# A change to a kernel

A Trainium2 kernel in raw Bass. Each change is traced through the code before it is run; then its result is given, and at the end why.

## The inputs

From the reference program:

~~~python
D_MODEL = 1024
BATCH = 1
SEQ = 512
DEPTH = 2
N_MIXERS = 2
EPS = 1e-6
NEG_INF = -1e30
HG_HEADS = 8
HG_DK = 128
HG_DV = D_MODEL // HG_HEADS
HG_CHUNK = 64
NSA_HEADS = 16
NSA_KV = 4
NSA_GROUP = NSA_HEADS // NSA_KV
NSA_HD = D_MODEL // NSA_HEADS
CMP_LEN = 32
CMP_STRIDE = 16
SEL_LEN = 64
SEL_TOPK = 16
WINDOW = 512
Q_BLOCK = 32
FORCED_SCORE = 1e4
D_FF = 2816
CONV_W = 3
DEPTH_2 = 1
FFN_RES_WEIGHT = 0.5
CONV_DIM = D_MODEL
CONV_K = 3
GLA_HEADS = 4
GLA_DK = D_MODEL // 2 // GLA_HEADS
GLA_DV = D_MODEL // GLA_HEADS
GLA_QK = GLA_HEADS * GLA_DK
GLA_V = GLA_HEADS * GLA_DV
GATE_RANK = 16
GATE_TAU = 16.0
CHUNK = 64
IN_SIZES = (CONV_DIM, CONV_DIM, CONV_DIM, GLA_QK, GLA_QK, GLA_V, GATE_RANK, GLA_V, D_MODEL, D_MODEL)
IN_COLS = sum(IN_SIZES)
SPLIT_POINTS = tuple(int(s) for s in np.cumsum(IN_SIZES)[:-1])
_drawn_inputs = setup_inputs
def setup_inputs(seed=0):
    out = dict(first_inputs(seed))
    for name, value in second_inputs(seed + 1).items():
        if name != "x":
            out[name + "_2"] = value
    return out
def setup_inputs(seed=0):
    import zlib
    import numpy as np
    out = dict(_drawn_inputs(seed))
    spreads = {}
    factors = {'norm_mix': 4.277,
     'norm_ffn': 4.864,
     'hg_gnorm': 8.0,
     'nsa_cmp_pe': 4.323,
     'ffn_conv_b': 7.454,
     'norm_ffn1_g_2': 5.104,
     'norm_mix_g_2': 2.9,
     'gate_b_2': 4.664,
     'gla_norm_g_2': 96.659,
     'norm_ffn2_g_2': 36.008,
     'final_norm_g_2': 20.286}
    for name, (base, spread) in spreads.items():
        noise = np.random.default_rng([zlib.crc32(name.encode()), seed]).standard_normal(out[name].shape)
        drawn = base * np.exp(spread * noise) if base else spread * noise
        out[name] = __import__('jax').numpy.asarray(drawn.astype(out[name].dtype))
    for name, factor in factors.items():
        out[name] = (out[name] * factor).astype(out[name].dtype)
    return out
~~~

## The kernel

This version passes the check below. Parts that the changes do not touch are left out, as marked.

~~~python
import numpy as np
import concourse.bass as bass
from concourse import mybir
from contextlib import ExitStack
ALU = mybir.AluOpType
ACT = mybir.ActivationFunctionType
F32 = mybir.dt.float32
F32R = mybir.dt.float32r
U32 = mybir.dt.uint32
AX = mybir.AxisListType
P = 128
T = 512
D = 1024
KT = D // P
FF = 2816
FT = FF // P
UNIT = 1024
# ... lines 18 to 20 left out
CHUNK = 64
NCHUNK = T // CHUNK
NSA_HEADS, NSA_GROUPS, HD = 16, 4, 64
CMP_LEN, CMP_STRIDE = 32, 16
NCMP = (T - CMP_LEN) // CMP_STRIDE + 1
NC2 = NCMP + NCMP % 2
MASKED = 1e30
KB = 1024
FULL = slice(0, T)
HALVES = (slice(0, T // 2), slice(T // 2, T))
COLS = {}
def _columns():
    at = 0
# ... lines 34 to 41 left out
NCOLS = _columns()
# ... lines 43 to 49 left out
    def up(self, *key):
        self.count += 1
        self.points[key] = self.count
        return self.sem
    def also(self, *key):
        self.points[key] = self.count
# ... lines 56 to 59 left out
class Queue:
    def __init__(self, eng):
        self.eng, self.seen = eng, {}
    def wait_ge(self, sem, value):
        if value > self.seen.get(sem.name, 0):
            self.seen[sem.name] = value
            self.eng.wait_ge(sem, value)
class Dry:
    def __getattr__(self, name):
        return self
    def __call__(self, *args, **kw):
# ... lines 71 to 77 stand in the diff
        return b
class Walk:
    def __init__(self):
        self.u, self.n, self.taken, self.sums = 0, 0, 0, []
class Head:
    pass
def stream_plan():
    ada = [[("a", "ada", (l, g, kp), UNIT) for g in range(12) for kp in range(4)] for l in range(2)]
    def fm(name, tiles):
        return [("w", name, (n,), UNIT) for n in tiles]
    def mix(main, extra):
        out, e = [], 0
        for i, u in enumerate(main):
            out.append(u)
            want = (i + 1) * len(extra) // len(main)
            out += extra[e:want]
            e = want
        return out
# ... lines 96 to 99 left out
    def up(name):
        return fm(name, [t for j in range(FT) for t in (j, FT + j)])
# ... lines 102 to 110 stand in the diff
    plan += up("up1") + down("down1")
    plan += up("bup1") + down("bdown1")
# ... lines 113 to 125 left out
OFF_Q = [0, 128, 384, 768]
NSA_STEPS = [(pair, half, 4 * (2 * (pair // 4) + half) + pair % 4) for pair in range(8) for half in range(2)]
K_CHUNKS = [(k0, min(8, FT - k0)) for k0 in range(0, FT, 8)]
def build(nc, dram):
    plan = stream_plan()
    units = [u for u, entry in enumerate(plan) if entry[0] == "w"]
    n_w = len(units)
    with ExitStack() as ctx:
# ... lines 134 to 136 left out
        def mark(name):
            m = Mark(sem(name))
            marks.append(m)
            return m
        filled = mark("psum_filled")
        weights_hi, weights_lo = mark("weights_hi"), mark("weights_lo")
        ada_added, mod_made = mark("ada_added"), mark("mod_made")
        constants, start_act, start_vec = mark("constants"), mark("start_act"), mark("start_vec")
# ... lines 145 to 159 left out
        h_hi = perm("h_hi", [P, KT, T], F32R)
        h_lo = perm("h_lo", [P, KT, T], F32R)
# ... lines 162 to 168 left out
        mod = perm("mod", [P, 2, 48], F32)
        gain = perm("gain", [P, KT], F32)
        ones = perm("ones", [P, P], F32)
        mean_d = perm("mean_d", [P, P], F32)
        ident = perm("ident", [P, P], F32)
        c_act = perm("c_act", [P, KT], F32)
        eps = cols[:, NCOLS:NCOLS + 1]
        table_probe = cols[:, NCOLS + 1:NCOLS + 2]
        lb = perm("lb", [P, 8], F32)
        one_m_lb = perm("one_m_lb", [P, 8], F32)
        arena = top[0]
        ends = [arena]
        def at(name, offset, shape, dt=F32):
            size = int(np.prod(shape[1:])) * 4
            ends.append(arena + offset + size)
            return nc.alloc_sbuf_tensor_at(name, shape, dt, offset=arena + offset)
        psum = [ctx.enter_context(nc.psum_tensor(f"bank{i}", [P, T], F32))[:, :] for i in range(8)]
        def col(name, i=0, n=1):
            a, _ = COLS[name]
            return cols[:, a + i:a + i + n]
        place, emptied = {}, {}
        def bank(*key):
            return psum[place.get(key, 0)]
# ... lines 192 to 198 left out
                return dram[name][index[0], :, index[1] * P:index[1] * P + n]
            return dram[name][index[0], index[1]]
# ... lines 201 to 208 stand in the diff
                self.act, self.vec, self.pool = mark(f"{tag}_act"), mark(f"{tag}_vec"), mark(f"{tag}_pool")
                o = [base]
                def take(name, shape, dt=F32):
                    size = int(np.prod(shape[1:])) * 4
                    t = at(f"{tag}_{name}", o[0], shape, dt)
                    o[0] += (size + 31) // 32 * 32
                    return t
# ... lines 216 to 225 left out
                self.rstd = take("rstd", [P, T])
                self.mask = take("mask", [P, 4 * CHUNK], U32)
# ... lines 228 to 240 stand in the diff
        first_rstd = at("first_rstd", 94 * KB, [P, T])
        nsa_o = at("nsa_o", 0, [P, 8, T])
# ... lines 243 to 256 left out
        def little(name, shape, dt=F32):
# ... lines 258 to 297 left out
        def stage(name, chunks, scale, norm, weight=None):
# ... lines 299 to 301 left out
        HG_OUT = stage("hg_out", [(0, KT)], lambda n: mod[:, 0, 16 + n:17 + n], 1)
# ... lines 303 to 311 left out
        def tensor_program(e):
# ... lines 313 to 322 stand in the diff
                return psum[b]
            def fold(keep=0):
                while len(walk.sums) > keep:
                    l, g, a = walk.sums.pop(0)
                    out = open_bank(S, "mod", l, g)
                    w.wait_ge(*ada_added(l, g, 3))
                    w.wait_ge(*constants("ones"))
                    for i in range(4):
                        m = e.matmul(out[:, i:i + 1], ada_acc[a][:, i * P:(i + 1) * P], ones[:, 0:1], start=True, stop=True)
                    m.then_inc(filled.up("mod", l, g), 1)
# ... lines 333 to 344 left out
            def take(*names):
                q = walk.taken
                follow(q + (len(names) if rest[0] is not None else 4))
                for i, n in enumerate(names):
                    assert plan[units[q + i]][1:3] == n, (plan[units[q + i]], n)
                walk.taken += len(names)
                return list(range(q, q + len(names)))
# ... lines 352 to 361 stand in the diff
                        hi, lo = w_hi[q % SPLIT_SLOTS], w_lo[q % SPLIT_SLOTS]
                        w.wait_ge(*weights_lo(q))
                        w.wait_ge(*ready(k))
# ... lines 365 to 370 left out
            def mean_of_squares(norm, half, which=0):
# ... lines 372 to 377 left out
                w.wait_ge(*norm_act("square", norm, KT - 1, which, half))
                e.matmul(out, mean_d[:, :], square_slots[which][(KT - 1) % 2][:, tokens], start=False,
                         stop=True).then_inc(filled.up("mean", norm, half, which), 1)
            def means(norm, half):
                if NORMS[norm][3]:
                    mean_of_squares(norm, half, 1)
# ... lines 384 to 390 stand in the diff
                    multiply(outs, qs, FULL, src, ready, 0, KT, True, True, names)
                elif rest[0] is not None:
# ... lines 393 to 397 left out
                    multiply(outs, qs, HALVES[1], (h_hi, h_lo), h_made(norm, 1), 0, KT, True, True, names)
                    filled.also("h_read", norm)
# ... lines 400 to 406 stand in the diff
                    q, = take((name, (group, kp)))
                    hi, lo = w_hi[q % SPLIT_SLOTS], w_lo[q % SPLIT_SLOTS]
                    w.wait_ge(*weights_lo(q))
                    for tok in range(4):
# ... lines 411 to 415 left out
                        for j in range(2):
                            k = 2 * kp + j
                            ws = slice(j * T, (j + 1) * T)
                            w.wait_ge(*norm_vec("h", norm, k, 0 if tok < 2 else 1))
# ... lines 420 to 422 left out
                        if kp == 3 or tok == 3:
                            m.then_inc(filled.up(name, group, tok) if kp == 3 else filled.up("part", q), 1)
# ... lines 425 to 436 stand in the diff
                        whole = k0 + nk == end
# ... lines 438 to 440 left out
                outs = [open_bank(G, s.name, n, half) for half in range(2)]
# ... lines 442 to 493 left out
            def output(s, h, d, v, v0):
# ... lines 495 to 499 left out
                for i in range(4):
                    e.matmul(out[:, i * P:(i + 1) * P], v[:, i, v0 + d * P:v0 + (d + 1) * P], sc[:, i, :], start=True, stop=False)
                    for c in range(max(2 * i, 1), 2 * i + 2):
                        cs = slice(c * CHUNK, (c + 1) * CHUNK)
# ... lines 504 to 508 left out
                    mean_of_squares(0, 2)
# ... lines 510 to 534 stand in the diff
            hi, lo = w_hi[q % SPLIT_SLOTS], w_lo[q % SPLIT_SLOTS]
            out = open_bank(G, "nsa_gate", 0)
            w.wait_ge(*weights_lo(q))
            for tok in range(4):
                c = slice(tok * P, (tok + 1) * P)
                for k in range(KT):
                    ws = slice(48 * k, 48 * k + 48)
                    to = out[:, 48 * tok:48 * tok + 48]
# ... lines 543 to 597 left out
                w.wait_ge(*nsa_vec("keys", tile))
# ... lines 599 to 725 left out
        def scalar_program(e):
# ... lines 727 to 739 left out
            def split_to(to):
                while walk.n < min(to, n_w):
                    step()
            def take(n=1):
                split_to(walk.taken + (n if rest[0] is not None else 4))
                walk.taken += n
# ... lines 746 to 841 left out
            def keys_copy(s, h):
                w.wait_ge(*filled(s.tag, "kst", h))
                e.activation(s.kst[:, :, :].rearrange("p a b -> p (a b)"), bank(s.tag, "kst", h),
                             ACT.Copy).then_inc(s.act.up("kst", h), 1)
                emptied[s.tag, "kst", h] = s.act("kst", h)
# ... lines 847 to 859 left out
            def attention_rms(s, h):
                w.wait_ge(*filled(s.tag, "mean", h))
                if h >= 1:
                    w.wait_ge(*s.vec("normed", h - 1))
                e.activation(s.rstd[:, :], bank(s.tag, "mean", h), ACT.Ln, bias=eps[:, 0:1]).then_inc(s.act.up("ln", h), 1)
                emptied[s.tag, "mean", h] = s.act("ln", h)
                w.wait_ge(*s.act("ln", h))
                e.activation(s.rstd[:, :], s.rstd[:, :], ACT.Exp, scale=-0.5).then_inc(s.act.up("rstd", h), 1)
# ... lines 868 to 872 left out
            for k in range(KT):
                if k >= 2:
                    w.wait_ge(*norm_pool("sum", 0, 0, k - 2))
                e.activation(square_slots[0][k % 2], x[:, k, :], ACT.Square).then_inc(norm_act.up("square", 0, k, 0, 2), 1)
# ... lines 877 to 880 left out
            for g in range(2):
                for kp in range(4):
# ... lines 883 to 938 stand in the diff
            for kp in range(4):
# ... lines 940 to 942 left out
            for tok in range(4):
                src = bank("nsa_v", 0, tok).rearrange("p (g d) -> p g d", d=HD)
# ... lines 945 to 959 left out
                        e.activation(k2[rows, par, br, 0, :], src, ACT.Copy).then_inc(nsa_act.up("keys", tile, par, rows.start), 1)
# ... lines 961 to 1163 left out
        def vector_program(e):
# ... lines 1165 to 1167 left out
            def fold(keep=0):
                while len(walk.sums) > keep:
                    l, g = walk.sums.pop(0)
                    w.wait_ge(*filled("mod", l, g))
                    w.wait_ge(cols_landed, 16)
                    e.tensor_tensor(mod[:, l, 4 * g:4 * g + 4], bank("mod", l, g)[:, 0:4], col("ada_b", 48 * l + 4 * g, 4),
                                    ALU.add).then_inc(mod_made.up(l, g), 1)
                    emptied["mod", l, g] = mod_made(l, g)
# ... lines 1176 to 1200 left out
                            e.tensor_scalar(acc, ws, c_act[:, 0:1], None, ALU.mult).then_inc(ada_added.up(l, g, kp, "first"), 1)
# ... lines 1202 to 1213 left out
            def split_to(to):
                while walk.n < min(to, n_w):
                    step()
            def take(n=1):
                split_to(walk.taken + (n if rest[0] is not None else 4))
                walk.taken += n
# ... lines 1220 to 1246 left out
                e.tensor_tensor(r, r1, bank("mean", norm, half, 1)[:, 0:T // 2], ALU.mult).then_inc(norm_vec.up("var1", norm, half), 1)
# ... lines 1248 to 1356 left out
            def mask_scores(s, h):
                sc = s.sc[h % s.n_sc]
                w.wait_ge(*filled(s.tag, "scores", h))
                w.wait_ge(*s.pool("sc_zero"))
                if h >= s.n_sc:
                    w.wait_ge(*filled(s.tag, "o", h - s.n_sc, s.dv // P - 1))
                for i in range(2):
                    half = slice(64 * i, 64 * i + 64)
                    m, src = (a[half, 0:4 * CHUNK].rearrange("p (c t) -> p c t", t=CHUNK) for a in (s.mask, bank(s.tag, "scores", h)))
                    e.copy_predicated(sc[half, :, half], m, src).then_inc(s.vec.up("masked" if i else "masked0", h), 1)
                emptied[s.tag, "scores", h] = s.vec("masked", h)
            def running_sum(s, h, out, logs):
                w.wait_ge(*s.pool("const"))
                e.tensor_tensor_scan(out, s.reset[:, :], logs, 0.0, ALU.mult, ALU.add).then_inc(s.vec.up("sum", h), 1)
# ... lines 1371 to 1384 left out
            def weigh(s, h, q, k):
                nb = s.nb
                kd, qd, qi, dec = s.kd[h % 2], s.qd[h % 2], s.qi[h % 2], s.dec[h % 2]
                ends_ = qi[:, :].rearrange("p (c s) -> p c s", s=CHUNK)[:, :, CHUNK - 1:CHUNK]
                w.wait_ge(*s.act("qi", h))
                if h >= 2:
# ... lines 1391 to 1400 stand in the diff
                w.wait_ge(*s.act("q", h))
                e.tensor_tensor(qd[:, :], qd[:, :], q, ALU.mult).then_inc(s.vec.up("qd", h), 1)
            def state_chain(s, h):
                dv = s.dv
                per = 2 * (T // dv)
                st, dec = s.st, s.dec[h % 2]
# ... lines 1407 to 1423 left out
            def mask_made(s):
                m = s.mask[:, :]
                w.wait_ge(*s.pool("mask"))
                e.tensor_copy(m.rearrange("p (c t) -> p c t", t=CHUNK), s.sc[0][:, :, 0:CHUNK]).then_inc(s.vec.up("mask"), 1)
            w.wait_ge(cols_landed, 16)
            e.tensor_tensor(lb[:, :], col("hg_lb", 0, 8), col("hg_lb", 8, 8), ALU.subtract).then_inc(start_vec.up("lb"), 1)
            w.wait_ge(*start_act("lb"))
            e.tensor_scalar(one_m_lb[:, :], lb[:, :], -1.0, 1.0, ALU.mult, ALU.add).then_inc(start_vec.up("one_m_lb"), 1)
            while walk.u < 17:
# ... lines 1433 to 1487 stand in the diff
                take()
# ... lines 1489 to 1491 left out
            for tok in range(4):
                src = bank("nsa_v", 0, tok).rearrange("p (g d) -> p g d", d=HD)
# ... lines 1494 to 1503 left out
                w.wait_ge(*nsa_act("keys", tile, 1, 64))
# ... lines 1505 to 1508 left out
                                        ALU.subtract).then_inc(nsa_vec.up("keys", tile), 1)
# ... lines 1510 to 1600 left out
                        e.tensor_scalar(dst, dst, sums[late % 2][:, 1, i:i + 1], None, ALU.mult).then_inc(nsa_vec.up("gated", late), 1)
# ... lines 1602 to 1625 left out
                e.tensor_tensor(no_lo[:, i, :], nsa_o[:, i, :], no_hi[:, i, :].bitcast(F32), ALU.subtract).then_inc(nsa_vec.up("split", i), 1)
# ... lines 1627 to 1668 left out
                e.tensor_scalar(t, t, 1.0 / 16.0, None, ALU.mult).then_inc(gla.vec.up("log", h), 1)
# ... lines 1670 to 1680 left out
                    e.tensor_tensor(o, o, gla_r[(2 * h + i) % 4][:, :], ALU.mult).then_inc(gla.vec.up("gated", 2 * h + i), 1)
# ... lines 1682 to 1715 left out
                e.tensor_tensor(g_lo[:, i, :], gla_o[:, i, :], g_hi[:, i, :].bitcast(F32), ALU.subtract).then_inc(gla.vec.up("split", i), 1)
# ... lines 1717 to 1733 left out
        def gpsimd_program(e):
# ... lines 1735 to 1743 left out
                            e.tensor_scalar(ssum, slot, 1.0, None, ALU.mult).then_inc(norm_pool.up("sum", norm, which, 0), 1)
                        else:
                            w.wait_ge(*norm_pool("sum", norm, which, k - 1))
                            e.tensor_tensor(ssum, ssum, slot, ALU.add).then_inc(norm_pool.up("sum", norm, which, k), 1)
# ... lines 1748 to 1764 left out
            def exponents(s, h, b):
# ... lines 1766 to 1771 left out
                e.tensor_tensor(ks[:, :].rearrange("p (c s) -> p c s", s=CHUNK),
                                chunks[:, :, CHUNK - 1:CHUNK].to_broadcast([P, NCHUNK, CHUNK]), chunks,
                                ALU.subtract).then_inc(s.pool.up("ks_diff", h), 1)
                if nb > 1:
                    w.wait_ge(*s.vec("kd_diff", h))
                    e.affine_select(out=kd[:, :, :, :], in_=kd[:, :, :, :], compare_op=ALU.is_ge, fill=-1.0e4, base=bs - 1,
                                    pattern=[[0, NCHUNK], [bs, nb], [-1, CHUNK]],
                                    channel_multiplier=0).then_inc(s.pool.up("kd_masked", h), 1)
# ... lines 1780 to 1786 stand in the diff
                w.wait_ge(*s.vec("dec", h))
                e.tensor_tensor(qi, qi, q, ALU.mult).then_inc(s.pool.up("qi", h), 1)
# ... lines 1789 to 1792 left out
            e.memset(ones[:, :], 1.0).then_inc(constants.up("ones"), 1)
            w.wait_ge(*constants("ones"))
# ... lines 1795 to 1804 stand in the diff
            e.iota(dist[:, :], pattern=[[-1, T]], base=384, channel_multiplier=1,
                   allow_small_or_imprecise_dtypes=True).then_inc(nsa_pool.up("iota"), 1)
            w.wait_ge(*nsa_pool("iota"))
            e.affine_select(out=dist[:, :], in_=dist[:, :], compare_op=ALU.is_ge, fill=MASKED, base=384, pattern=[[-1, T]],
                            channel_multiplier=1).then_inc(nsa_pool.up("dist"), 1)
# ... lines 1810 to 1830 left out
                    e.tensor_scalar(bias_h[n % 2][:, :], dist[:, :], -slope / scale, None, ALU.mult).then_inc(nsa_pool.up("bias", n), 1)
# ... lines 1832 to 1835 left out
                        e.tensor_scalar(dst, dst, sums[late % 2][:, 2, i:i + 1], None, ALU.mult).then_inc(nsa_pool.up("gated", late), 1)
# ... lines 1837 to 1909 left out
    hg, nsa, b_in = a["hg_w_in"][0], a["nsa_w_in"][0], a["w_in_2"][0]
# ... lines 1911 to 1928 left out
    ada = a["ada_w"].reshape(2, 4, 2, P, 12, T).transpose(0, 4, 1, 3, 2, 5)
# ... lines 1930 to 1933 left out
        "hg_q": _tiles(hg[:, 0:D]), "hg_f": _tiles(hg[:, D:2 * D]), "hg_v": _wide(hg[:, 2 * D:3 * D]),
        "hg_g": _tiles(hg[:, 3 * D:4 * D]), "hg_out": _tiles(a["hg_w_out"][0]),
# ... lines 1936 to 1958 left out
~~~

## The check

Each version is built for the chip and then run in the instruction-level simulator with its race detector on. The run must end, and the outputs must be finite and agree with the reference within bounds. A version can fail by a data race, a semaphore race, a deadlock, NaN or inf, wrong values, a read of memory that it has not written, or a refusal by the build. The simulator fills memory that was never written with NaN and refuses most reads of bytes that still belong to an earlier tile.

## Change 1, to the kernel above

~~~diff
--- before.py
+++ after.py
@@ -71,7 +71,7 @@
         return self
 class Ring:
     def __init__(self, banks):
-        self.banks, self.at, self.holder = banks, 0, {}
+        self.banks, self.at = banks, 0
     def next(self):
         b = self.banks[self.at % len(self.banks)]
         self.at += 1
@@ -102,9 +102,9 @@
     heads = [u for h in range(8) for name in ("hg_f", "hg_q", "hg_g") for u in fm(name, [h])]
     values = tm("hg_v", range(2))
     plan = ada[0][:15] + values[:1] + ada[0][15:16] + values[1:4]
-    plan += mix(values[4:] + heads, ada[0][16:]) + fm("hg_out", range(8))
+    plan += mix(values[4:], ada[0][16:22]) + mix(heads, ada[0][22:40]) + fm("hg_out", range(8))
     ffn0 = up("up0") + down("down0")
-    plan += mix(ffn0[:-8], ada[1]) + ffn0[-8:]
+    plan += mix(ffn0[:-8], ada[0][40:] + ada[1]) + ffn0[-8:]
     plan += tm("nsa_v", range(1)) + [("w", "nsa_gate", (0,), 8 * 48)]
     plan += fm("nsa_kv", (0, 1, 2, 3, 4, 6)) + fm("nsa_q", range(4)) + fm("nsa_kv", (5, 7)) + fm("nsa_q", range(4, 8))
     plan += fm("nsa_out", range(8))
@@ -201,8 +201,28 @@
         square_slots = ((hh32[:, 6, :], hh32[:, 7, :]), (hh32[:, 2, :], hh32[:, 3, :]))
         square_sums = (hh32[:, 5, :], hh32[:, 4, :])
         rstd = hl32[:, 7, :]
-        hg_o = at("hg_o", 0, [P, 8, T])
-        hg_v = at("hg_v_tm", 16 * KB, [P, 4, D])
+        hg_act, hg_vec, hg_pool = mark("hg_act"), mark("hg_vec"), mark("hg_pool")
+        HG_SQUARES = (16, 32, 64)
+        hg_at = [0]
+        def hg_take(name, shape, dt=F32):
+            t = at(f"hg_{name}", hg_at[0], shape, dt)
+            hg_at[0] += (int(np.prod(shape[1:])) * 4 + 31) // 32 * 32
+            return t
+        on_hi, on_lo = hg_take("on_hi", [P, 8, T], F32R), hg_take("on_lo", [P, 8, T], F32R)
+        hg_v = hg_take("v_tm", [P, 4, D])
+        hg_e = hg_take("e", [P, 8, T])
+        hg_kq = hg_take("kq", [P, 2, T])
+        hg_b, hg_f = hg_take("b", [P, T]), hg_take("f", [P, T])
+        hg_sq, hg_rstd, hg_ot = hg_take("sq", [P, T]), hg_take("rstd", [P, T]), hg_take("ot", [P, T])
+        hg_g = [hg_take(f"g{i}", [P, T]) for i in range(2)]
+        hg_kst, hg_sc, hg_st = hg_take("kst", [P, 4, P]), hg_take("sc", [P, 4, P]), hg_take("st", [P, 3, P])
+        hg_dec = [hg_take(f"dec{i}", [P, 4]) for i in range(2)]
+        hg_mask, hg_reset = hg_take("mask", [P, T], U32), hg_take("reset", [P, T])
+        hg_mean = hg_take("mean", [P, P])
+        hg_ks, hg_qi = hg_e[:, 5, :], [hg_e[:, 6 + i, :] for i in range(2)]
+        def halves_of(t, first, second, span):
+            n = int(np.prod(t.shape[1:]))
+            return bass.AP(tensor=t, offset=first, ap=[[n, P], [span, T // span], [second - first + span // 2, 2], [1, span // 2]])
         class Gated:
             def __init__(self, tag, base, dv, block):
                 self.tag, self.dv, self.block, self.nb = tag, dv, block, CHUNK // block
@@ -228,13 +248,6 @@
                 self.mean = take("mean", [P, P])
                 self.reset = take("reset", [P, T])
                 self.end = o[0]
-        hg = Gated("hg", 32 * KB, P, 16)
-        hg_b = [at(f"hg_b{i}", hg.end + 2 * KB * i, [P, T]) for i in range(2)]
-        hg_k = [at(f"hg_k{i}", hg.end + 2 * KB * (2 + i), [P, T]) for i in range(2)]
-        hg_q = at("hg_q", hg.end + 8 * KB, [P, T])
-        hg_g = [at(f"hg_g{i}", hg.end + 2 * KB * (5 + i), [P, T]) for i in range(3)]
-        on_hi = at("hg_on_hi", 16 * KB, [P, 8, T], F32R)
-        on_lo = at("hg_on_lo", 32 * KB, [P, 8, T], F32R)
         mid_hi = at("mid_hi", 0, [P, FT, T], F32R)
         mid_lo = at("mid_lo", 44 * KB, [P, FT, T], F32R)
         act_sb = [at(f"act{i}", (88 + 2 * i) * KB, [P, T]) for i in range(3)]
@@ -313,10 +326,11 @@
             w = Queue(e)
             walk = Walk()
             G, S, O = Ring(range(4)), Ring(range(4, 7)), Ring([7])
+            holder = {}
             rest = [None]
             def open_bank(ring, *key):
                 b = ring.next()
-                before, ring.holder[b] = ring.holder.get(b), key
+                before, holder[b] = holder.get(b), key
                 place[key] = b
                 if before in emptied:
                     w.wait_ge(*emptied[before])
@@ -352,10 +366,10 @@
             def follow_ahead(n):
                 for _ in range(2):
                     follow(min(walk.n + 1, walk.taken - n + 4))
-            def multiply(outs, qs, tokens, src, ready, k0, nk, first, last, keys, between=None):
+            def multiply(outs, qs, tokens, src, ready, k0, nk, first, last, keys, between=None, w0=0):
                 for i in range(nk):
                     k = k0 + i
-                    ws = slice(i * P, (i + 1) * P)
+                    ws = slice((w0 + i) * P, (w0 + i + 1) * P)
                     if between is not None and i == between[0]:
                         between[1]()
                     for out, q, key in zip(outs, qs, keys):
@@ -384,7 +398,7 @@
                 mean_of_squares(norm, half, 0)
             def h_made(norm, half):
                 return lambda k: norm_vec("h", norm, k, half)
-            def products(norm, names, src=None, ready=None):
+            def products(norm, names, src=None, ready=None, folds=True):
                 qs = take(*((n, (i,)) for n, i in names))
                 outs = [open_bank(G, n, i) for n, i in names]
                 if src is not None:
@@ -400,7 +414,8 @@
                 else:
                     multiply(outs, qs, FULL, (h_hi, h_lo), h_made(norm, 1), 0, KT, True, True, names)
                     filled.also("h_read", norm)
-                fold()
+                if folds:
+                    fold()
             def token_products(norm, name, group):
                 outs = [open_bank(G, name, group, tok) for tok in range(4)]
                 for kp in range(4):
@@ -425,12 +440,12 @@
                     filled.also("unit", q)
                     filled.also("h_read", norm)
                     fold()
-            def add_to_x(s, src, ready):
+            def add_to_x(s, src, ready, begin=0):
                 n_chunks = len(s.chunks)
                 end = s.chunks[-1][0] + s.chunks[-1][1]
                 def unit(n, *chunks):
                     return take(*((s.name, (n, k0) if n_chunks > 1 else (n,)) for k0, nk in chunks))
-                for n in range(KT - 1):
+                for n in range(begin, KT - 1):
                     out = open_bank(G, s.name, n)
                     for k0, nk in s.chunks:
                         q, = unit(n, (k0, nk))
@@ -510,25 +525,89 @@
             fold()
             for g in range(2):
                 token_products(0, "hg_v", g)
-            for h in range(10):
-                if 1 <= h < 9:
-                    scores(hg, h - 1)
-                if h < 8:
-                    products(0, [("hg_f", h)])
+            HG, HS = Ring(range(3)), Ring(range(3, 7))
+            def hg_product(name, h, folds=False):
+                q, = take((name, (h,)))
+                out = open_bank(HG, name, h)
+                multiply([out], [q], FULL, (h_hi, h_lo), h_made(0, 1), 0, KT, True, True, [(name, h)])
+                filled.also("h_read", 0)
+                if folds:
+                    fold()
+            def hg_scores(h):
+                out = open_bank(HS, "hg_scores", h)
+                w.wait_ge(*hg_vec("weighed", h))
+                for c in range(4):
+                    cs = slice(c * P, (c + 1) * P)
+                    e.matmul(out[:, cs], hg_e[:, 0, cs], hg_e[:, 1, cs], start=True, stop=True)
+                for c in range(4):
+                    for i, half in reversed(list(enumerate(HG_SQUARES))):
+                        for a in range(0, P, 2 * half):
+                            keys = slice(c * P + a, c * P + a + half)
+                            queries = slice(c * P + a + half, c * P + a + 2 * half)
+                            m = e.matmul(out[a:a + half, queries], hg_e[:, 2 + i, keys], hg_e[:, 2 + i, queries], start=True, stop=True)
+                m.then_inc(filled.up("hg_scores", h), 1)
+                out = open_bank(HS, "hg_kst", h)
+                w.wait_ge(*constants("ident"))
+                for c in range(4):
+                    cs = slice(c * P, (c + 1) * P)
+                    m = e.transpose(out[:, cs], hg_ks[:, cs], ident[:, :])
+                m.then_inc(filled.up("hg_kst", h), 1)
+            def hg_states(h):
+                out = open_bank(HS, "hg_states", h)
+                w.wait_ge(*hg_act("kst", h))
+                w.wait_ge(*hg_act("v", 1, 3))
+                for c in range(3):
+                    m = e.matmul(out[:, c * P:(c + 1) * P], hg_kst[:, c, :], hg_v[:, c, h * P:(h + 1) * P], start=True, stop=True)
+                m.then_inc(filled.up("hg_states", h), 1)
+            def hg_output(h):
+                out = open_bank(O, "hg_o", h)
+                w.wait_ge(*hg_vec("masked", h))
+                w.wait_ge(*hg_vec("states", h))
+                for c in range(4):
+                    cs = slice(c * P, (c + 1) * P)
+                    m = e.matmul(out[:, cs], hg_v[:, c, h * P:(h + 1) * P], hg_sc[:, c, :], start=True, stop=c == 0)
+                    if c > 0:
+                        m = e.matmul(out[:, cs], hg_st[:, c - 1, :], hg_qi[h % 2][:, cs], start=False, stop=True)
+                m.then_inc(filled.up("hg_o", h), 1)
+            def hg_mean_of_squares(h):
+                out = open_bank(HS, "hg_mean", h)
+                w.wait_ge(*hg_act("square", h))
+                w.wait_ge(*hg_pool("const"))
+                e.matmul(out, hg_mean[:, :], hg_sq[:, :], start=True, stop=True).then_inc(filled.up("hg_mean", h), 1)
+            for h in range(8):
+                hg_product("hg_f", h, folds=True)
                 if h >= 2:
-                    out = open_bank(S, "hg", "mean", h - 2)
-                    w.wait_ge(*hg.act("square", h - 2))
-                    w.wait_ge(*hg.pool("const"))
-                    e.matmul(out, hg.mean[:, :], hg.sq[0][:, :], start=True, stop=True).then_inc(filled.up("hg", "mean", h - 2), 1)
-                if 1 <= h < 9:
-                    states(hg, h - 1, hg_v, (h - 1) * P, hg.act("v", 1, 3))
-                if h < 8:
-                    products(0, [("hg_q", h)])
-                if 1 <= h < 9:
-                    output(hg, h - 1, 0, hg_v, (h - 1) * P)
-                if h < 8:
-                    products(0, [("hg_g", h)])
-            add_to_x(HG_OUT, (on_hi, on_lo), lambda k: hg.vec("split", k))
+                    hg_mean_of_squares(h - 2)
+                if h >= 1:
+                    hg_scores(h - 1)
+                hg_product("hg_q", h)
+                if h >= 1:
+                    hg_states(h - 1)
+                hg_product("hg_g", h)
+                if h >= 1:
+                    hg_output(h - 1)
+            qs = take(*(("hg_out", (n,)) for n in range(4)))
+            outs = [open_bank(G, "hg_out", n) for n in range(3)]
+            def out_part(n, k0, nk):
+                last = k0 + nk == KT
+                multiply([outs[n]], [qs[n]], FULL, (on_hi, on_lo), lambda k: hg_vec("split", k), k0, nk, k0 == 0, last,
+                         [("hg_out", n) if last else ("part", qs[n], k0)], w0=k0)
+            out_part(0, 0, 6)
+            fold()
+            hg_mean_of_squares(6)
+            hg_scores(7)
+            out_part(1, 0, 6)
+            hg_states(7)
+            out_part(2, 0, 6)
+            hg_output(7)
+            outs.append(open_bank(G, "hg_out", 3))
+            out_part(3, 0, 6)
+            hg_mean_of_squares(7)
+            for n in range(4):
+                out_part(n, 6, 1)
+            for n in range(4):
+                out_part(n, 7, 1)
+            add_to_x(HG_OUT, (on_hi, on_lo), lambda k: hg_vec("split", k), begin=4)
             ffn(0)
             token_products(2, "nsa_v", 0)
             q, = take(("nsa_gate", (0,)))
@@ -883,56 +962,82 @@
                     take()
                 for tok in range(4):
                     w.wait_ge(*filled("hg_v", g, tok))
-                    e.activation(hg_v[:, tok, g * T:(g + 1) * T], bank("hg_v", g, tok), ACT.Copy).then_inc(hg.act.up("v", g, tok), 1)
-                    emptied["hg_v", g, tok] = hg.act("v", g, tok)
+                    e.activation(hg_v[:, tok, g * T:(g + 1) * T], bank("hg_v", g, tok), ACT.Copy).then_inc(hg_act.up("v", g, tok), 1)
+                    emptied["hg_v", g, tok] = hg_act("v", g, tok)
             for h in range(10):
-                late = h - 1
-                if 0 <= late < 8:
-                    keys_copy(hg, late)
+                late, older = h - 1, h - 2
                 if h < 8:
                     take()
-                    k = hg_k[h % 2][:, :]
-                    s = hg.sq[1][:, :]
+                elif h == 8:
+                    split_to(walk.taken + 4)
+                if 0 <= late < 8:
+                    w.wait_ge(*filled("hg_g", late))
+                    if late >= 2:
+                        w.wait_ge(*hg_vec("split", late - 2))
+                    e.activation(hg_g[late % 2][:, :], bank("hg_g", late), ACT.Sigmoid).then_inc(hg_act.up("g", late), 1)
+                if h < 8:
+                    f = hg_f[:, :]
                     w.wait_ge(*filled("hg_f", h))
                     if h >= 1:
-                        w.wait_ge(*hg.vec("sum", h - 1))
-                    e.activation(s, bank("hg_f", h), ACT.Sigmoid).then_inc(hg.act.up("f", h), 1)
+                        w.wait_ge(*hg_vec("sum", h - 1))
+                    e.activation(f, bank("hg_f", h), ACT.Sigmoid).then_inc(hg_act.up("f", h), 1)
+                    if h >= 1:
+                        w.wait_ge(*hg_vec("weighed", h - 1))
+                    e.activation(hg_kq[:, 0, :], bank("hg_f", h), ACT.Sigmoid, scale=-1.0).then_inc(hg_act.up("k", h), 1)
+                    emptied["hg_f", h] = hg_act("k", h)
+                    w.wait_ge(*hg_act("f", h))
+                    w.wait_ge(*start_vec("one_m_lb"))
+                    e.activation(f, f, ACT.Ln, scale=one_m_lb[:, h:h + 1], bias=lb[:, h:h + 1]).then_inc(hg_act.up("log", h), 1)
+                if older >= 0:
+                    r = hg_rstd[:, :]
+                    w.wait_ge(*filled("hg_mean", older))
+                    if older >= 1:
+                        w.wait_ge(*hg_vec("normed", older - 1))
+                    e.activation(r, bank("hg_mean", older), ACT.Ln, bias=eps[:, 0:1]).then_inc(hg_act.up("ln", older), 1)
+                    emptied["hg_mean", older] = hg_act("ln", older)
+                    w.wait_ge(*hg_act("ln", older))
+                    e.activation(r, r, ACT.Exp, scale=-0.5).then_inc(hg_act.up("rstd", older), 1)
+                if 0 <= late < 8:
+                    w.wait_ge(*filled("hg_kst", late))
+                    if late >= 1:
+                        w.wait_ge(*filled("hg_states", late - 1))
+                    e.activation(hg_kst[:, :, :].rearrange("p a b -> p (a b)"), bank("hg_kst", late),
+                                 ACT.Copy).then_inc(hg_act.up("kst", late), 1)
+                    emptied["hg_kst", late] = hg_act("kst", late)
+                if h < 8:
+                    b = hg_b[:, :]
+                    take()
+                    w.wait_ge(*hg_vec("sum", h))
+                    if h >= 1:
+                        w.wait_ge(*filled("hg_kst", h - 1))
+                    for c in range(4):
+                        cs, end = slice(c * P, (c + 1) * P), (c + 1) * P
+                        e.activation(hg_ks[:, cs], b[:, cs], ACT.Exp, scale=-1.0, bias=b[:, end - 1:end]).then_inc(hg_act.up("ks", h), 1)
                     if h >= 2:
-                        w.wait_ge(*hg.vec("kd", h - 2))
-                        w.wait_ge(*hg.pool("ks", h - 2))
-                    e.activation(k, bank("hg_f", h), ACT.Sigmoid, scale=-1.0).then_inc(hg.act.up("k", h), 1)
-                    emptied["hg_f", h] = hg.act("k", h)
-                if 0 <= late < 8:
-                    w.wait_ge(*filled("hg_g", late))
-                    if late >= 3:
-                        w.wait_ge(*hg.vec("gated", late - 3))
-                    e.activation(hg_g[late % 3][:, :], bank("hg_g", late), ACT.Sigmoid).then_inc(hg.act.up("g", late), 1)
-                if h < 8:
-                    w.wait_ge(*hg.act("f", h))
-                    w.wait_ge(*start_vec("one_m_lb"))
-                    e.activation(s, s, ACT.Ln, scale=one_m_lb[:, h:h + 1], bias=lb[:, h:h + 1]).then_inc(hg.act.up("log", h), 1)
-                if h >= 2:
-                    attention_rms(hg, h - 2)
+                        w.wait_ge(*filled("hg_o", h - 2))
+                    e.activation(hg_dec[h % 2][:, :].unsqueeze(2), b.rearrange("p (c s) -> p c s", s=P)[:, :, P - 1:P],
+                                 ACT.Exp).then_inc(hg_act.up("dec", h), 1)
+                    e.activation(hg_qi[h % 2], b, ACT.Exp).then_inc(hg_act.up("qi", h), 1)
+                    diagonal, squares = (hg_e[:, i:j, :].rearrange("p a s -> p (a s)") for i, j in ((0, 2), (2, 5)))
+                    w.wait_ge(*hg_vec("diagonal", h))
+                    e.activation(diagonal, diagonal, ACT.Exp).then_inc(hg_act.up("diagonal", h), 1)
+                    w.wait_ge(*filled("hg_q", h))
+                    if h >= 1:
+                        w.wait_ge(*hg_vec("weighed", h - 1))
+                    e.activation(hg_kq[:, 1, :], bank("hg_q", h), ACT.Identity, scale=one_m_lb[:, h:h + 1]).then_inc(hg_act.up("q", h), 1)
+                    emptied["hg_q", h] = hg_act("q", h)
+                    w.wait_ge(*hg_vec("squares", h))
+                    e.activation(squares, squares, ACT.Exp).then_inc(hg_act.up("squares", h), 1)
+                if older >= 0:
+                    w.wait_ge(*hg_vec("gated", older))
+                    e.activation(on_hi[:, older, :], hg_g[older % 2][:, :], ACT.Copy).then_inc(hg_act.up("split", older), 1)
                 if h < 8:
                     take()
-                    w.wait_ge(*filled("hg_q", h))
-                    if h >= 1:
-                        w.wait_ge(*hg.vec("qd", h - 1))
-                        w.wait_ge(*hg.pool("qi", h - 1))
-                    e.activation(hg_q[:, :], bank("hg_q", h), ACT.Copy).then_inc(hg.act.up("q", h), 1)
-                    emptied["hg_q", h] = hg.act("q", h)
-                    exponentials(hg, h, hg_b[h % 2][:, :])
                 if 0 <= late < 8:
-                    w.wait_ge(*filled("hg", "o", late, 0))
+                    w.wait_ge(*filled("hg_o", late))
                     if late >= 1:
-                        w.wait_ge(*filled("hg", "mean", late - 1))
-                    e.activation(hg.sq[0][:, :], bank("hg", "o", late, 0), ACT.Square).then_inc(hg.act.up("square", late), 1)
-                if h < 8:
-                    take()
-            w.wait_ge(*filled("hg", "o", 7, 0))
-            for h in range(8):
-                w.wait_ge(*hg.vec("gated", h))
-                e.activation(on_hi[:, h, :], hg_o[:, h, :], ACT.Copy).then_inc(hg.act.up("split", h), 1)
+                        w.wait_ge(*filled("hg_mean", late - 1))
+                    e.activation(hg_sq[:, :], bank("hg_o", late), ACT.Square).then_inc(hg_act.up("square", late), 1)
             load_table(ACT.Ln)
             add_to_x(HG_OUT)
             ffn(0)
@@ -1391,10 +1496,7 @@
                     w.wait_ge(*s.vec("states", h - 2))
                 e.tensor_copy(dec[:, :].unsqueeze(2), ends_).then_inc(s.vec.up("dec", h), 1)
                 w.wait_ge(*s.act("kd", h))
-                if s is hg:
-                    w.wait_ge(*s.vec("k", h))
-                else:
-                    w.wait_ge(*s.act("k", h))
+                w.wait_ge(*s.act("k", h))
                 k4 = k.rearrange("p (c s) -> p c s", s=CHUNK).unsqueeze(2).to_broadcast([P, NCHUNK, nb, CHUNK])
                 e.tensor_tensor(kd[:, :, :, :], kd[:, :, :, :], k4, ALU.mult).then_inc(s.vec.up("kd", h), 1)
                 w.wait_ge(*s.act("qd", h))
@@ -1433,55 +1535,102 @@
                 step()
             fold()
             norm_tiles(0, range(KT), 2, norm_gain(0), during=(1, 3, 5))
-            mask_made(hg)
+            w.wait_ge(*hg_pool("mask"))
+            e.tensor_copy(hg_mask[:, :], hg_sc[:, :, :].rearrange("p c t -> p (c t)")).then_inc(hg_vec.up("mask"), 1)
             for g in range(2):
                 for kp in range(4):
                     take()
                     fold()
             for h in range(10):
                 late, older = h - 1, h - 2
-                if 0 <= late < 8:
-                    mask_scores(hg, late)
                 if h < 8:
                     take()
+                elif h == 8:
+                    split_to(walk.taken + 4)
+                if 0 <= late < 8:
+                    g = hg_g[late % 2][:, :]
+                    w.wait_ge(*hg_act("g", late))
+                    e.tensor_tensor(g, g, bank("hg_g", late), ALU.mult).then_inc(hg_vec.up("g", late), 1)
+                    emptied["hg_g", late] = hg_vec("g", late)
+                if h < 8:
+                    w.wait_ge(*hg_act("log", h))
+                    w.wait_ge(*hg_pool("const"))
+                    if h >= 1:
+                        w.wait_ge(*hg_act("qi", h - 1))
+                        w.wait_ge(*hg_vec("squares", h - 1))
+                    e.tensor_tensor_scan(hg_b[:, :], hg_reset[:, :], hg_f[:, :], 0.0, ALU.mult, ALU.add).then_inc(hg_vec.up("sum", h), 1)
+                if 0 <= late < 8:
+                    w.wait_ge(*filled("hg_scores", late))
+                    w.wait_ge(*hg_pool("sc_zero"))
+                    if late >= 1:
+                        w.wait_ge(*filled("hg_o", late - 1))
+                    e.copy_predicated(hg_sc[:, :, :].rearrange("p c t -> p (c t)"), hg_mask[:, :],
+                                      bank("hg_scores", late)).then_inc(hg_vec.up("masked", late), 1)
+                    emptied["hg_scores", late] = hg_vec("masked", late)
                     fold()
-                if 0 <= late < 8:
-                    g = hg_g[late % 3][:, :]
-                    w.wait_ge(*hg.act("g", late))
-                    e.tensor_tensor(g, g, bank("hg_g", late), ALU.mult).then_inc(hg.vec.up("g", late), 1)
-                    emptied["hg_g", late] = hg.vec("g", late)
                 if h < 8:
-                    k, b = hg_k[h % 2][:, :], hg_b[h % 2][:, :]
-                    w.wait_ge(*hg.act("k", h))
-                    e.tensor_scalar(k, k, one_m_lb[:, h:h + 1], None, ALU.mult).then_inc(hg.vec.up("k", h), 1)
-                    w.wait_ge(*hg.act("log", h))
-                    if h >= 2:
-                        w.wait_ge(*hg.act("qi", h - 2))
-                        w.wait_ge(*hg.pool("ks_diff", h - 2))
-                    running_sum(hg, h, b, hg.sq[1][:, :])
-                    exponents(hg, h, b)
+                    if h >= 1:
+                        w.wait_ge(*filled("hg_kst", h - 1))
+                    w.wait_ge(*hg_vec("sum", h))
+                    blocks = hg_b[:, :].rearrange("p (n s) -> p n s", s=16)
+                    middle = blocks[:, :, 7:8].to_broadcast([P, T // 16, 16])
+                    k_to, q_to = (hg_e[:, i, :].rearrange("p (n s) -> p n s", s=16) for i in range(2))
+                    e.tensor_tensor(k_to, middle, blocks, ALU.subtract).then_inc(hg_vec.up("diagonal_k", h), 1)
+                    e.tensor_tensor(q_to, blocks, middle, ALU.subtract).then_inc(hg_vec.up("diagonal", h), 1)
+                    for i, half in enumerate(HG_SQUARES):
+                        spans = hg_b[:, :].rearrange("p (n s) -> p n s", s=2 * half)
+                        to = hg_e[:, 2 + i, :].rearrange("p (n s) -> p n s", s=2 * half)
+                        last = spans[:, :, half - 1:half].to_broadcast([P, T // (2 * half), half])
+                        e.tensor_tensor(to[:, :, 0:half], last, spans[:, :, 0:half], ALU.subtract).then_inc(hg_vec.up("keys", h, i), 1)
+                        e.tensor_tensor(to[:, :, half:], spans[:, :, half:], last, ALU.subtract).then_inc(hg_vec.up("squares", h), 1)
                 if older >= 0:
-                    o = hg_o[:, older, :]
-                    w.wait_ge(*hg.act("rstd", older))
-                    w.wait_ge(*hg.act("square", older))
-                    e.scalar_tensor_tensor(out=o, in0=bank("hg", "o", older, 0), scalar=col("gnorm"), in1=hg.rstd[:, :], op0=ALU.mult,
-                                           op1=ALU.mult).then_inc(hg.vec.up("normed", older), 1)
-                    emptied["hg", "o", older, 0] = hg.vec("normed", older)
-                    w.wait_ge(*hg.vec("normed", older))
-                    e.tensor_tensor(o, o, hg_g[older % 3][:, :], ALU.mult).then_inc(hg.vec.up("gated", older), 1)
-                if 0 <= late < 8:
-                    state_chain(hg, late)
+                    o, g = hg_ot[:, :], hg_g[older % 2][:, :]
+                    w.wait_ge(*hg_act("rstd", older))
+                    w.wait_ge(*hg_act("square", older))
+                    if older >= 1:
+                        w.wait_ge(*hg_vec("gated", older - 1))
+                    e.scalar_tensor_tensor(out=o, in0=bank("hg_o", older), scalar=col("gnorm"), in1=hg_rstd[:, :], op0=ALU.mult,
+                                           op1=ALU.mult).then_inc(hg_vec.up("normed", older), 1)
+                    emptied["hg_o", older] = hg_vec("normed", older)
+                    w.wait_ge(*hg_vec("normed", older))
+                    w.wait_ge(*hg_vec("g", older))
+                    e.tensor_tensor(g, g, o, ALU.mult).then_inc(hg_vec.up("gated", older), 1)
                 if h < 8:
                     take()
-                    fold()
-                    weigh(hg, h, hg_q[:, :], hg_k[h % 2][:, :])
+                if 0 <= late < 8:
+                    dec, src = hg_dec[late % 2], bank("hg_states", late)
+                    w.wait_ge(*filled("hg_states", late))
+                    if late >= 1:
+                        w.wait_ge(*filled("hg_o", late - 1))
+                    w.wait_ge(*hg_act("dec", late))
+                    e.tensor_copy(hg_st[:, 0, :], src[:, 0:P]).then_inc(hg_vec.up("state", late, 0), 1)
+                    w.wait_ge(*hg_vec("state", late, 0))
+                    e.scalar_tensor_tensor(out=hg_st[:, 1, :], in0=hg_st[:, 0, :], scalar=dec[:, 1:2], in1=src[:, P:2 * P], op0=ALU.mult,
+                                           op1=ALU.add).then_inc(hg_vec.up("state", late, 1), 1)
+                    w.wait_ge(*hg_vec("state", late, 1))
+                    e.scalar_tensor_tensor(out=hg_st[:, 2, :], in0=hg_st[:, 1, :], scalar=dec[:, 2:3], in1=src[:, 2 * P:3 * P], op0=ALU.mult,
+                                           op1=ALU.add).then_inc(hg_vec.up("states", late), 1)
+                    emptied["hg_states", late] = hg_vec("states", late)
+                if h < 8:
+                    kq = hg_kq[:, :, :]
+                    w.wait_ge(*hg_act("diagonal", h))
+                    w.wait_ge(*hg_act("k", h))
+                    w.wait_ge(*hg_act("q", h))
+                    e.tensor_tensor(hg_e[:, 0:2, :], hg_e[:, 0:2, :], kq, ALU.mult).then_inc(hg_vec.up("weigh_diagonal", h), 1)
+                    w.wait_ge(*hg_act("ks", h))
+                    w.wait_ge(*hg_act("qi", h))
+                    inter = hg_e[:, 5:8, :][:, 0:2 + h % 2:1 + h % 2, :]
+                    e.tensor_tensor(inter, inter, kq, ALU.mult).then_inc(hg_vec.up("weigh_inter", h), 1)
+                    w.wait_ge(*hg_act("squares", h))
+                    for i, half in enumerate(HG_SQUARES):
+                        to = halves_of(hg_e, (2 + i) * T, (2 + i) * T, 2 * half)
+                        e.tensor_tensor(to, to, halves_of(hg_kq, 0, T, 2 * half), ALU.mult).then_inc(hg_vec.up("weighed", h), 1)
+                if older >= 0:
+                    w.wait_ge(*hg_act("split", older))
+                    e.tensor_tensor(on_lo[:, older, :], hg_g[older % 2][:, :], on_hi[:, older, :].bitcast(F32),
+                                    ALU.subtract).then_inc(hg_vec.up("split", older), 1)
+                if h < 8:
                     take()
-                    fold()
-            w.wait_ge(*filled("hg", "o", 7, 0))
-            for h in range(8):
-                w.wait_ge(*hg.act("split", h))
-                w.wait_ge(*hg.vec("gated", h))
-                e.tensor_tensor(on_lo[:, h, :], hg_o[:, h, :], on_hi[:, h, :].bitcast(F32), ALU.subtract).then_inc(hg.vec.up("split", h), 1)
             add_to_x(HG_OUT)
             ffn(0)
             for kp in range(4):
@@ -1780,7 +1929,7 @@
             def weigh(s, h, q, k):
                 ks, qi = s.ks[h % 2][:, :], s.qi[h % 2][:, :]
                 w.wait_ge(*s.act("ks", h))
-                w.wait_ge(*(s.vec("k", h) if s is hg else s.act("k", h)))
+                w.wait_ge(*s.act("k", h))
                 e.tensor_tensor(ks, ks, k, ALU.mult).then_inc(s.pool.up("ks", h), 1)
                 w.wait_ge(*s.act("qi", h))
                 w.wait_ge(*s.act("q", h))
@@ -1795,10 +1944,17 @@
             e.affine_select(out=ident[:, :], in_=ident[:, :], compare_op=ALU.not_equal, fill=1.0, base=0, pattern=[[-1, P]],
                             channel_multiplier=1).then_inc(constants.up("ident"), 1)
             square_sums_of(0)
-            gated_constants(hg)
-            for h in range(8):
-                exponents(hg, h, hg_b[h % 2][:, :])
-                weigh(hg, h, hg_q[:, :], hg_k[h % 2][:, :])
+            e.memset(hg_mean[:, :], 1.0 / P)
+            e.memset(hg_sc[:, :, :], 1.0).then_inc(hg_pool.up("ones"), 1)
+            w.wait_ge(*hg_pool("ones"))
+            e.affine_select(out=hg_sc[:, :, :], in_=hg_sc[:, :, :], compare_op=ALU.is_ge, fill=0.0, base=0, pattern=[[0, 4], [1, P]],
+                            channel_multiplier=-1).then_inc(hg_pool.up("mask"), 1)
+            e.memset(hg_reset[:, :], 1.0).then_inc(hg_pool.up("reset"), 1)
+            r = hg_reset[:, :].rearrange("p (c s) -> p c s", s=P)
+            w.wait_ge(*hg_pool("reset"))
+            e.memset(r[:, :, 0:1], 0.0).then_inc(hg_pool.up("const"), 1)
+            w.wait_ge(*hg_vec("mask"))
+            e.memset(hg_sc[:, :, :], 0.0).then_inc(hg_pool.up("sc_zero"), 1)
             square_sums_of(1)
             square_sums_of(2)
             w.wait_ge(*filled("down0", KT - 1, 1))
~~~

### Trace

1. Hunks in order.
- `Ring` loses `holder`. `tensor_program` gets one `holder` dict, indexed by bank and shared by every ring.
- The plan moves `ada[0][40:]` (groups 10, 11) into the ffn0 mix. Heads are mixed with `ada[0][22:40]`.
- The hg buffers are laid out anew: `hg_e` [P,8,T], `hg_kq`, `hg_b`, `hg_f`, `hg_sq`, `hg_rstd`, `hg_ot`, `hg_g` x2, `hg_kst`, `hg_sc`, `hg_st`, `hg_dec`, `hg_mask`, `hg_reset`, `hg_mean`.
- `multiply` gets `w0`, `products` gets `folds`, and `add_to_x` gets `begin`.
- Tensor head loop: rings HG (banks 0-2) and HS (3-6) beside S (4-6), G (0-3) and O (7). The first four hg_out tiles are computed in parts.
- ScalarE and VectorE head loops are rewritten for 128-wide chunks. GpSimd keeps only the constants.

2. Score geometry. Squares run in the order half = 64, 32, 16.
- half 64: keys 0-63, queries 64-127.
- half 32: a = 0, 64.
- half 16: a = 0, 32, 64, 96.
- Output partitions start at 0/32/64/96, as the tile rule in the Trainium skill (TensorE page) demands. The squares are disjoint, and with the 16-blocks of the full product they cover every key <= query. Each uses `start=True` and nothing accumulates afterwards, so clearing the written bits loses nothing. This is sound.

3. Output accumulation. For c = 0 there is one matmul with start and stop. For c = 1..3 a start is followed at once by its `start=False` partner on the same columns. The next start clears the bits of finished columns only. Closed by `start=False, stop=True` standing directly behind its start.

4. Combined multiply operands. `hg_e[:, 5:8, :][:, 0:2 + h % 2:1 + h % 2, :]` gives rows 5, 6 for even h and 5, 7 for odd h, matching `hg_qi[h % 2]`. `halves_of(hg_e, (2+i)*T, (2+i)*T, 2*half)` has steps [span], [span/2], [1]: keys half, then queries half. For `hg_kq` with first 0 and second T, the middle step is T + span/2, so keys come from row 0 and queries from row 1 at +half. Indices agree.

5. Buffer reuse. `hg_b` is rewritten by the scan at h. Its ScalarE readers end with `hg_act("qi", h - 1)`, and its VectorE readers with `hg_vec("squares", h - 1)`. Both are awaited. `hg_ks` is rewritten after `filled("hg_kst", h - 1)`. `hg_e` rows 0-4 are written after that same wait, and the transpose is issued behind the scores matmuls, which complete in program order. These close.

6. Banks over the head loop.
- HG: f -> 0, q -> 1, g -> 2 for every h.
- HS at h=1: scores(0) -> 3, kst(0) -> 4, states(0) -> 5.
- HS at h=2: mean(0) -> 6, scores(1) -> 3, kst(1) -> 4, states(1) -> 5. With four openings per head this repeats, so `hg_mean` is in bank 6 for every h from 2 to 7.
- S is stepped only by `fold` inside this loop, in the order 4, 5, 6, each opened for `("mod", l, g)`.

7. Which heads fold? Each group needs four ada units. `mix(heads, ada[0][22:40])` puts (i+1)*18//24 ada units behind head unit i.
- Group 5 (ada 20-23) completes behind i=2.
- Group 6 behind i=7, since 8*18//24 = 6.
- Group 7 behind i=13, since 14*18//24 = 10.
- Group 8 behind i=18, since 19*18//24 = 14.
- Group 9 behind i=23.
- The take of hg_f at head h reaches units up to 3h+3, thus ada units behind i <= 3h+2. Folding happens only at `hg_product("hg_f", h, folds=True)`, so the folds fall at h = 0, 2, 4, 6, 7 for groups 5, 6, 7, 8, 9.
- Groups 6-9 are four consecutive openings of a three-bank ring. Whatever the starting position of S (its earlier use is partly left out), at least one of them is bank 6, at some h >= 2.

8. Question: what must happen before that bank is opened again? Right after hg_f and its fold, the tensor queue runs `hg_mean_of_squares(h - 2)`, whose `open_bank(HS, "hg_mean", h)` takes bank 6. The shared `holder[6]` is `("mod", 0, g)`, so `w.wait_ge(*emptied[before])` waits for `mod_made(0, g)`. Only afterwards comes `hg_scores(h - 1)`.

9. Who raises `mod_made(0, g)`? VectorE's `fold()`. In the new head loop its only call is in `if 0 <= late < 8:`, behind `copy_predicated`. Ahead of it stands `w.wait_ge(*filled("hg_scores", late))` with late = h-1. The calls after the second and third `take()` are gone. The fold of head h-1 came before this, and by the tensor walk the group's sum was not folded until hg_f of head h. For group 6 the last ada unit is stepped at the third take of h=1, after that head's only fold, so it is left for h=2. For group 7 (i=13) the same units arrive at the third take of h=3 or the first of h=4, so vec folds at h=4. Groups 8 and 9 behave alike.

10. The cycle for that h:
- TensorE waits for mod_made(0, g) before mean(h-2), with scores(h-1) behind it on the in-order queue.
- VectorE waits for filled("hg_scores", h-1) before it folds group g.
- Neither can move. ScalarE cannot help: it stops at `filled("hg_mean", h-2)`.
- Could the hidden `follow`/`step` bodies fold earlier? A `fold(keep=1)` inside them would fold nothing with one group pending. Those lines are left out, but the printed call sites suggest no earlier fold.

11. Would other placements have been safe? In bank 4 or 5 the mod holder is met by kst(h-1) or states(h-1), both issued after scores(h-1), so VectorE gets past the mask and folds. Only bank 6 closes the cycle. This confirms that the fault turns on mean coming before scores.

12. Remaining places.
- hg_out parts: the three G openings wait on hg_f/q/g of head 7. `split_to(walk.taken + 4)` at h=8 completes units 32-35 before they are needed.
- Groups 10, 11 are stepped early in ffn0, before the down0 gate.
- No fault in either place.

13. Weighing. The data paths, indices and reuse waits that can be seen hold. The circular wait on bank 6 follows from bank arithmetic independent of the starting position of S, and is met inside the head loop before any output exists. The forecast is a hang: TensorE on mod_made against VectorE on hg_scores.

Verdict before the run: it deadlocks (chance of passing: 12 in 100).

### Result

The version deadlocked.

~~~text
DeadlockException: Deadlock detected!
simulate(): machine quiescent with 19 timeline(s) still parked — deadlock:
  core 0 I-14345: parked on SemWait { wait: SyncWait { sync_type: semaphore, id: 100, ant_name: Some("psum_filled"), wait_mode: sem_ge_imm, wait_value: Some(51), wait_reg: None }, receive_overhead_ns: 8 }
  core 0 I-17674: parked on SemWait { wait: SyncWait { sync_type: semaphore, id: 100, ant_name: Some("psum_filled"), wait_mode: sem_ge_imm, wait_value: Some(52), wait_reg: None }, receive_overhead_ns: 7 }
[cut]
~~~

## Trying a fix

Step 10's cycle: the printed waits fit `hg_mean` at `psum_filled` 51 (ScalarE) and `hg_scores` at 52 (VectorE), likely h = 4 and group 7; the other timelines are cut. VectorE has to fold before waiting for the scores, so its call moves ahead of that wait.

~~~diff
--- before.py
+++ after.py
@@ -1560,4 +1560,5 @@
                         w.wait_ge(*hg_vec("squares", h - 1))
                     e.tensor_tensor_scan(hg_b[:, :], hg_reset[:, :], hg_f[:, :], 0.0, ALU.mult, ALU.add).then_inc(hg_vec.up("sum", h), 1)
+                fold()
                 if 0 <= late < 8:
                     w.wait_ge(*filled("hg_scores", late))
@@ -1568,5 +1569,4 @@
                                       bank("hg_scores", late)).then_inc(hg_vec.up("masked", late), 1)
                     emptied["hg_scores", late] = hg_vec("masked", late)
-                    fold()
                 if h < 8:
                     if h >= 1:
~~~

After the first take of head h both walks have reached the same units, and TensorE folds behind `hg_f` of h, before the mean. Its bank's earlier holder is released by work of earlier heads, so VectorE's wait for the fill ends and `mod_made` rises. No semaphore total or buffer changes. The risk is a wait in the left-out step bodies, or a race or wrong value in the new head code that the hang hid. Chance of passing: 82 in 100.

The patched version passed the check.

The run confirms that the cycle is gone and no second fault stood behind it; it does not test either edit alone, and it was not on a chip. The patch cures the fault and keeps the plan and rings. At h = 0 VectorE now waits for group 5's fill before its subtractions, so that overlap is given up. "VectorE has to fold before" is too strong: keeping mods out of the mean's bank would also do. "Both walks have reached the same units" leans on left-out step bodies. "Released by work of earlier heads" does not fit group 5: it is folded at h = 0, so its bank's earlier holder is from before the head loop.

## Why change 1 failed

An engine that owes a bank's release may not first wait for work queued behind that bank's opening. The rule comes from the code: TensorE's queue is in order, and `emptied[before]` is one more wait on it. Before the change `scores(hg, h - 1)` was issued ahead of hg_f's fold and the mean, so VectorE's mask could always finish and reach its fold. The same semaphore waits would hang a chip.

The trace in hindsight. Steps 8 to 10 decided it: bank 6, `mod_made` and the fold behind the mask. Step 7 listed h = 4 among its fold trips without settling which would hang.

Step 9 is loose in "Groups 8 and 9 behave alike": group 8 (i = 18) is completed at the second take of h = 5, but group 9 (i = 23) at the first take of h = 7, ahead of that head's fold. With group 7 in bank 6, which likely holds but rests on a left-out line, they take banks 4 and 5 and stay out of the cycle. Its "third take of h=3 or the first of h=4" is the third of h = 3.

Step 10's doubt about folds inside the hidden `follow`/`step` bodies was a guess; the failing run settles that none broke the cycle. That run did not reach step 12's places, but the patched version keeps the same plan and hg_out parts and passed, which bears out its finding of no fault there.

To carry over. When two bank rings come to share banks and one holder table, list for each opening the earlier holder's release, and check that the releasing engine does not first wait for something queued behind that opening. Count over the trips, since here only the fold landing in the mean's bank closed the cycle.
